# A change to a kernel

A Trainium2 kernel in raw Bass. Each change is traced through the code before it is run; then its result is given, and at the end why.

## The inputs

From the reference program:

~~~python
D_MODEL = 1024
BATCH = 1
SEQ = 512
DEPTH = 2
CHUNK = 64
Q_BLOCK = 128
RMS_EPS = 1e-6
ROPE_THETA = 500000.0
MLA_ROPE_THETA = 10000.0
MACARON_WEIGHT = 0.5
N_MOD = 9
D_FF = 2816
FOX_HEADS = 8
FOX_HD = 64
FOX_GATE_BIAS = 3.0
DSA_HEADS = 8
DSA_HD = 64
DSA_ROT = DSA_HD // 4
IDX_HEADS = 4
IDX_HD = 64
IDX_ROT = IDX_HD // 4
DSA_TOPK_MAX = 256
MLA_HEADS = 8
MLA_NOPE = 128
MLA_ROPE = 64
MLA_V = 128
MLA_Q_LORA = 384
MLA_KV_LORA = 256
MLA_DOWN = MLA_Q_LORA + MLA_KV_LORA + MLA_ROPE
HYB_SIZES = (FOX_HEADS * FOX_HD, FOX_HEADS * FOX_HD, FOX_HEADS * FOX_HD, FOX_HEADS,
             DSA_HEADS * DSA_HD, DSA_HEADS * DSA_HD, DSA_HEADS * DSA_HD,
             IDX_HEADS * IDX_HD, IDX_HEADS, IDX_HD)
HYB_IN = sum(HYB_SIZES)
HYB_OUT = FOX_HEADS * FOX_HD + DSA_HEADS * DSA_HD
N_EVEN = (DEPTH + 1) // 2
N_ODD = DEPTH // 2
D_FF_2 = 4 * D_MODEL
EPS = 1e-6
NEG_BIG = -1e30
M_HEADS = 4
M_DIM = D_MODEL // 16
M_WIDTH = M_HEADS * M_DIM
M_CONV = 4
M_CHUNK = 128
def setup_inputs(seed=0):
    out = dict(first_inputs(seed))
    for name, value in second_inputs(seed + 1).items():
        if name != "x":
            out[name + "_2"] = value
    return out
def setup_inputs(seed=0):
    import zlib
    import numpy as np
    out = dict(_drawn_inputs(seed))
    spreads = {}
    factors = {'norm_g': 5.083,
     'fox_b_f': 3.504,
     'mla_q_norm': 8.0,
     'mla_kv_norm': 8.0,
     'mlstm_norm_g_2': 8.0,
     'diff_q_norm_g_2': 7.515,
     'diff_k_norm_g_2': 7.57,
     'diff_subln_g_2': 4.37,
     'hgrn_lb_param_2': 3.283,
     'hgrn_norm_g_2': 8.0}
    for name, (base, spread) in spreads.items():
        noise = np.random.default_rng([zlib.crc32(name.encode()), seed]).standard_normal(out[name].shape)
        drawn = base * np.exp(spread * noise) if base else spread * noise
        out[name] = __import__('jax').numpy.asarray(drawn.astype(out[name].dtype))
    for name, factor in factors.items():
        out[name] = (out[name] * factor).astype(out[name].dtype)
    return out
~~~

## The kernel

This version passes the check below. Parts that the changes do not touch are left out, as marked.

~~~python
import math
from contextlib import ExitStack
import numpy as np
import concourse.bass as bass
from concourse import mybir
F32 = mybir.dt.float32
F32R = mybir.dt.float32r
I32 = mybir.dt.int32
U32 = mybir.dt.uint32
ALU = mybir.AluOpType
ACT = mybir.ActivationFunctionType
AX = mybir.AxisListType
P = 128
T = 512
NB = T // P
# ... lines 16 to 23 left out
TOPK = 128
NEG = -1e30
LOWEST = -3e38
RMS_EPS = 1e-6
FOX_H = 8
DSA_H = 8
# ... lines 30 to 54 left out
def slab_loop(eng, n, body, chains=(), unroll=RING, peel=None):
# ... lines 56 to 60 left out
    if turns >= 2:
        for ch, per in chains:
# ... lines 63 to 68 left out
        for ch, _ in chains:
# ... lines 70 to 76 left out
        self.it, self.per, self.base = None, 0, 0
    def enter(self, per):
        self.base, self.per = self.n, per
# ... lines 80 to 86 left out
        self.eng.wait_ge(self.sem, self.n if self.it is None else self.it * self.per + self.n)
class Place:
    def __init__(self, eng, sems):
        self.eng, self.sems = eng, sems
        self.slab = self.group = self.ada = 0
# ... lines 92 to 98 stand in the diff
        self.eng.wait_ge(self.sems(name), self.seen[name])
    def passed(self, name, n=1):
        self.seen[name] = self.seen.get(name, 0) + n
    def groups_taken(self):
        if self.group:
# ... lines 104 to 112 left out
FQ, FK, DQ, DK, IQ, IK, GT, FV, DV, DMASK = 0, 4, 8, 12, 16, 18, 19, 20, 24, 28
CQ, CKV, KR, QN, QR, KN, MV = 0, 3, 5, 6, 14, 18, 26
XQ, XK, XO, AQ, AK, HQ, HF, HG, GI, GF, XV, AV, HV, SP = 0, 2, 4, 6, 10, 14, 16, 18, 20, 21, 22, 24, 28, 30
def build(nc, x, small, consts, consts2, pos, adab, w, out):
    with ExitStack() as ctx:
        sems = {}
        def s(name):
            if name not in sems:
                sems[name] = ctx.enter_context(nc.semaphore(name))
            return sems[name]
# ... lines 123 to 128 left out
        def over(name, shape, base, chunk=0):
# ... lines 130 to 132 left out
        big = sb("big", [P, 32, T])
        wk = sb("wk", [P, 6, T])
        tabs = sb("tabs", [P, 4, T])
        ring = sb("ring", [P, RING, SLAB])
        S = sb("S", [P, 2, T])
        E = sb("E", [P, 4, T])
        ET = sb("ET", [P, 2, T])
# ... lines 140 to 148 left out
        rt = sb("rt", [P, T])
        rstd = sb("rstd", [P, T])
        sq = sb("sq", [P, 2, T])
        st = sb("st", [P, 64])
        stat = sb("stat", [P, 4, 4])
# ... lines 154 to 159 left out
        w_hi = over("w_hi", [P, 2, SLAB], "S")
# ... lines 161 to 165 left out
        LP = [ctx.enter_context(nc.psum_tensor(f"LP{i}", [P, 2, T], F32)) for i in range(2)]
        XB = [ctx.enter_context(nc.psum_tensor(f"XB{i}", [P, T], F32)) for i in range(4)]
        LPF = [t[:, :, :].rearrange("p a b -> p (a b)") for t in LP]
        rts, rstds = [rt[:, :], cst2[:, NCONST2:NCONST2 + T]], [rstd[:, :], cst2[:, NCONST2 + T:NCONST2 + 2 * T]]
        def cc(name, a=0, n=None):
            t, (o, wd) = (cst, COFF[name]) if name in COFF else (cst2, COFF2[name])
# ... lines 172 to 177 stand in the diff
            return sm[:, SOFF[name][0] + a:SOFF[name][0] + a + n]
        def blk(b):
            return slice(b * P, (b + 1) * P)
        def half(i):
            return slice(64 * (i % 2), 64 * (i % 2) + 64)
# ... lines 183 to 185 left out
        fv, dv = vals(FV, T), vals(DV, T)
        mv = [vals(MV + 2 * i, 256) for i in range(3)] + [tmpf[:, 0:1024].rearrange("p (t c) -> p t c", c=256)]
        xv, av, hv = vals(XV, 256), vals(AV, T), vals(HV, 256)
        def ffn_order(up, down, ada, more=0):
            return [(up + "a", FC // 2, DC * 256, ada, 1), (down + "a", DC, FC // 2 * P, more, 1),
                    (up + "b", FC // 2, DC * 256, ada, 1), (down + "b", DC, FC // 2 * P, 0, 1)]
        ORDER = ffn_order("gu00", "dn00", FC // 2, 2)
        ORDER += [("hyb", 10, DC * 256, 0, 1), ("hybv", 4, DC * 256, 0, 1), ("hybo", 4, DC * 256, 0, 0)]
# ... lines 194 to 197 left out
        for l in range(DEPTH):
            ORDER += [(f"in{l}", 11, DC * 256, 0, 1), (f"inv{l}", 4, DC * 256, 0, 1), (f"wo{l}", 4, DC * 256, 0, 0)]
            for part in "ab":
                ORDER += [(f"up{l}{part}", 8, DC * 256, 0, 1), (f"down{l}{part}", DC, 16 * P, 0, 1)]
        WIDTH = {name: (n, width, ada) for name, n, width, ada, _ in ORDER}
        CUT = {name for name, _, _, _, two in ORDER if two}
        CUT_SLABS, slabs = [], 0
        for name, n, width, _, two in ORDER:
            CUT_SLABS += [(slabs + k, width) for k in range(n if two else 0)]
            slabs += n
        def beside(pl, name):
            n, _, ada = WIDTH[name]
            return min(ada, N_ADA - (UP0 + 1) - pl.ada) if ada else 0
# ... lines 211 to 222 left out
        def _(sp):
# ... lines 224 to 232 left out
            def load_first(slab):
                name, _, width, _, _ = ORDER[0]
# ... lines 235 to 276 left out
        def _(pe):
            pl = Place(pe, s)
            def mm(o, lhsT, rhs, start=True, stop=True):
                return pe.matmul(o, lhsT=lhsT, rhs=rhs, start=start, stop=stop)
# ... lines 281 to 285 left out
            def linear(name, kind, src, after=None):
                n, width, _ = WIDTH[name]
# ... lines 288 to 332 left out
            def square_sum(n, weights):
                if pl.norm:
                    pe.wait_ge(s("rt_ready"), pl.norm)
                for c in range(n):
                    pe.wait_ge(s("sq_ready"), pl.sq + c + 1)
# ... lines 338 to 341 left out
            def square_sums(n, weights):
                for i in range(n) if isinstance(n, int) else n:
                    pe.wait_ge(s("rt_ready"), pl.norm - (i > 0))
                    pe.wait_ge(s("sq_ready"), pl.sq + 1)
                    mm(XB[i % 2][:, :], weights, sq[:, i % 2, :]).then_inc(s("sq_used"), 1)
                    pl.sq += 1
                    pl.norm += 1
            def total_sum():
# ... lines 350 to 354 left out
                mm(XB[0][:, :], cc("ones"), sq[:, (DC - 1) % 2, :], start=False).then_inc(s("total_ready"), 1)
# ... lines 356 to 386 left out
            def rotate(chunks, weights, ready=None):
                for i, c in enumerate(chunks):
                    if ready:
                        pl.got(ready)
                    if pl.rope + i >= 2:
                        pe.wait_ge(s("rope_done"), pl.rope + i - 1)
                    mm(XB[1 + (pl.rope + i) % 2][:, :], weights, big[:, c, :]).then_inc(s("rot_done"), 1)
                pl.rope += len(chunks)
            def attention(heads, score, val, hd, maps=1):
                per = P // hd
                n_units = heads * NB
                pl.groups_taken()
                if pl.rope:
                    pe.wait_ge(s("rope_done"), pl.rope)
                u0, p0, h0 = pl.unit, pl.prob, pl.head
                for n in range(n_units + 3):
                    if n < n_units:
                        hh, qb = divmod(n, NB)
                        for m in range(maps):
                            k = u0 + n * maps + m
                            if k >= 2:
                                pe.wait_ge(s("smax_done"), k - 1)
                            score(hh, m, qb, XB[k % 2]).then_inc(s("scores_done"), 1)
                    if 0 <= n - 2 < n_units:
                        i, qb = n - 2, (n - 2) % NB
                        k = p0 + i
                        if k >= 2:
                            pe.wait_ge(s("pt_done"), k - 1)
                        pe.wait_ge(s("probs_done"), k + 1)
                        src = wk[:, 4 + k % 2, :] if maps == 2 else E[:, k % 4, :]
                        for b in range(qb + 1):
                            last = pe.transpose(XB[2 + k % 2][:, blk(b)], src[:, blk(b)], cc("ident"))
                        last.then_inc(s("transposed"), 1)
                    if n >= 3:
                        i = n - 3
                        hh, qb = divmod(i, NB)
                        k, g = p0 + i, h0 + hh // per
                        if i % (per * NB) == 0 and g >= 2:
                            pe.wait_ge(s("o_taken"), g - 1)
                        pe.wait_ge(s("pt_done"), k + 1)
                        o = LP[0][half(hh) if per == 2 else slice(0, P), g % 2, blk(qb)]
                        for b in range(qb + 1):
                            last = mm(o, val(hh, b), ET[:, k % 2, blk(b)], start=b == 0, stop=b == qb)
                        last.then_inc(s("pv_done"), 1)
                pl.unit += n_units * maps
                pl.prob += n_units
                pl.head += heads // per
            pe.wait_ge(s("cond_ready"), 1)
            for a in range(UP0):
                o = XB[3][:, 2 * a:2 * a + 2]
                if a % 2 == 0:
                    wa = first_ada(pe, a)
                    for f in range(2):
                        for c in range(DC):
                            last = mm(o[:, f:f + 1], wa[:, c * 256 + f * P:c * 256 + f * P + P],
                                      csil[:, c:c + 1], start=c == 0, stop=c == DC - 1)
                else:
# ... lines 444 to 446 left out
                    for f in range(2):
                        last = mm(o[:, f:f + 1], ada_acc[:, f * P:(f + 1) * P], cc("ones", 0, 1))
# ... lines 449 to 452 left out
            ffn("gu00", "dn00")
            src = norm(u_hi1)
            linear("hyb", "fm", src)
            linear("hybv", "tm", src)
            rotate(list(range(DQ, DQ + 8)) + [IQ, IQ + 1, IK], cc("rot16"))
# ... lines 458 to 470 stand in the diff
                qb, i = n // IDX_H + 1, n % IDX_H
                if n >= 2:
                    pe.wait_ge(s("idx_relu"), n - 1)
                mm(XB[n % 2][:, 0:(qb + 1) * P], big[half(i), IQ + i // 2, blk(qb)],
# ... lines 475 to 486 stand in the diff
            ffn("gu10", "dn10")
            linear("mlad", "fm", norm(u_hi1))
            square_sum(3, cc("ones"))
            square_sum(2, cc("ones"))
            pl.got("latent_ready", 2)
# ... lines 492 to 494 left out
            rotate([KR] + list(range(QR, QR + 4)), cc("rot64"))
            def mla_score(hh, _, qb, bank):
                W = (qb + 1) * P
                mm(bank[:, 0:W], big[:, QN + hh, blk(qb)], big[:, KN + hh, 0:W], stop=False)
                return mm(bank[:, 0:W], big[half(hh), QR + hh // 2, blk(qb)], big[half(hh), KR, 0:W],
                          start=False)
            attention(MLA_H, mla_score, lambda hh, b: mv[hh // 2][:, b, blk(hh % 2)], P)
            pe.wait_ge(s("o_taken"), pl.head)
# ... lines 503 to 506 left out
            for l in range(DEPTH):
                src = norm(u_hi2)
                linear(f"in{l}", "fm", src)
                linear(f"inv{l}", "tm", src,
                       after=lambda k: square_sums(range(2 * k, 2 * k + 2), cc("blk64")))
# ... lines 512 to 533 left out
                for n in range(4 * NB + 1):
                    hh, b = divmod(n, NB)
                    if n < 4 * NB:
                        if b == 0:
                            if l * 4 + hh:
                                pe.wait_ge(s("g_taken"), l * 4 + hh)
                            mm(XB[0][:, :], cc("ident")[0:4, hh:hh + 1].to_broadcast([4, P]),
                               gate_row(slice(0, 4), 5)).then_inc(s("g_ready"), 1)
                        if u0 + n >= 2:
                            pe.wait_ge(s("ms_ready"), u0 + n - 1)
                        mm(XB[1 + n % 2][:, 0:T - b * P], big[half(hh), XK + hh // 2, blk(b)],
                           big[half(hh), XQ + hh // 2, b * P:T]).then_inc(s("mqk_done"), 1)
# ... lines 546 to 548 left out
                for cp in range(2):
                    if cp:
                        pl.got("em_taken")
                    mm(XB[3][:, :], cc("sel4", cp * P, P)[0:4, :], gate_row(slice(0, 4), 1)).then_inc(s("em_ready"), 1)
                    square_sum(1, cc("blk64"))
                pl.got("em_taken")
                for cp in range(2):
                    for step in range(10):
                        pl.got("z_ready")
                        for j in range(2):
# ... lines 559 to 562 left out
                            bank, z = XB[k % 4], E[r, step % 2, :]
# ... lines 564 to 595 left out
        def _(act):
            pl = Place(act, s)
            def f(o, i, fn, **kw):
                return act.activation(o, i, fn, **kw)
            def rms(srcs, size):
                for c, src in enumerate(srcs):
                    if pl.sq + c >= 2:
                        act.wait_ge(s("sq_used"), pl.sq + c - 1)
                    f(sq[:, c % 2, :], src, ACT.Square).then_inc(s("sq_ready"), 1)
                pl.sq += len(srcs)
                act.wait_ge(s("sq_used"), pl.sq)
                if pl.norm:
                    act.wait_ge(s("rstd_ready"), pl.norm)
                f(rt[:, :], XB[0][:, :], ACT.Sqrt, scale=1.0 / size, bias=cc("eps")).then_inc(s("rt_ready"), 1)
                pl.norm += 1
            def square_one(i, src):
                if pl.sq >= 2:
                    act.wait_ge(s("sq_used"), pl.sq - 1)
                f(sq[:, i % 2, :], src, ACT.Square).then_inc(s("sq_ready"), 1)
# ... lines 615 to 628 left out
            def high(q, it=0):
# ... lines 630 to 634 left out
                f(w_hi[:, q % 2, 0:width], ring[:, slot, 0:width], ACT.Copy).then_inc(s("w_high"), 1)
# ... lines 636 to 650 left out
            def high_input(dst, shift=None):
                for c in range(DC + 1):
# ... lines 653 to 657 left out
                    if c:
                        if shift is not None:
                            pl.got("u_shifted")
                        f(dst[:, c - 1, :], u[:, c - 1, :], ACT.Copy).then_inc(s("u_high"), 1)
                pl.tu += DC
            def hrms(per=1, cut_at=(7,), normed=False):
                if pl.norm:
                    act.wait_ge(s("total_ready"), pl.seen.get("total_ready", 0))
                for c in range(DC):
# ... lines 667 to 675 left out
                    f(sq[:, c % 2, :] if c else sqa, h[:, c, :], ACT.Square).then_inc(s("h_squared"), 1)
# ... lines 677 to 680 left out
                f(rt[:, :], XB[0][:, :], ACT.Sqrt, scale=1.0 / D, bias=cc("eps")).then_inc(s("rt_ready"), 1)
# ... lines 682 to 686 left out
            def ffn(l, j, up, down, per=1):
# ... lines 688 to 692 left out
                for part in "ab":
                    g0, s0 = pl.group, pl.slab
                    def silu(k, it):
                        act.wait_ge(s("lin_done"), at(s0 + k + 1, it, RING))
                        p = (g0 + k) % 2
                        f(tmp[:, p, 0:T], LP[p][:, 0, :], ACT.Silu).then_inc(s("silu_done"), 1)
# ... lines 699 to 702 left out
                    if up + part == "gu11a":
                        pl.got("lb_shifted")
                        f(st[:, 22:26], st[:, 18:22], ACT.Exp).then_inc(s("lb_exp"), 1)
                        pl.got("lam_dots")
                        f(st[:, 46:50], st[:, 42:46], ACT.Exp).then_inc(s("lam_exp"), 1)
# ... lines 708 to 710 left out
            def angles(first):
                for i in range(first, first + 2):
                    pl.got("ang_ready")
                    f(tabs[:, i, :], big[:, 26 + i % 2, :], ACT.Sin).then_inc(s("tab_ready"), 1)
            def attention(heads, scale, hd, maps=1):
                n_units = heads * NB
                u0, p0 = pl.unit, pl.prob
                for n in range(n_units + 2):
                    if n < n_units:
                        W = (n % NB + 1) * P
                        for m in range(maps):
                            k = u0 + n * maps + m
                            act.wait_ge(s("smax_done"), k + 1)
                            if maps == 2:
                                if p0 + n >= 2:
                                    act.wait_ge(s("probs_done"), p0 + n - 1)
                            elif p0 + n >= 4:
                                act.wait_ge(s("transposed"), p0 + n - 3)
                            e = (2 * (p0 + n) + m) % 4 if maps == 2 else (p0 + n) % 4
                            f(E[:, e, 0:W], S[:, k % 2, 0:W], ACT.Exp, scale=scale, bias=stat[:, k % 4, 0:1],
                              accum_out=stat[:, k % 4, 1:2]).then_inc(s("exp_done"), 1)
                    if n >= 2:
                        k = p0 + n - 2
                        W = ((n - 2) % NB + 1) * P
                        act.wait_ge(s("transposed"), k + 1)
                        if k >= 2:
                            act.wait_ge(s("pv_done"), k - 1)
# ... lines 738 to 743 stand in the diff
            act.wait_ge(s("x_in"), 16)
            ffn(0, 0, "gu00", "dn00")
            hrms()
            high_input(u_hi1, (3 * 1) * DC)
            high(pl.cut + 1)
            layer("hyb")
            layer("hybv", last=True)
            def log_sigmoid_parts(row):
                pl.got("gate_abs")
                r = slice(0, row)
                f(gate_row(r, 2), gate_row(r, 2), ACT.Exp, scale=-1.0).then_inc(s("scalar_chain"), 1)
                pl.got("scalar_chain")
                f(gate_row(r, 2), gate_row(r, 2), ACT.Ln, bias=1.0).then_inc(s("gate_ln"), 1)
            log_sigmoid_parts(8)
            for n in range(3 * IDX_H):
                act.wait_ge(s("idx_done"), n + 1)
                if n >= 2:
# ... lines 761 to 768 stand in the diff
            hrms()
            high_input(u_hi1, (N_MOD + 3 * 1) * DC)
            high(pl.cut + 1)
            layer("mlad", last=True)
# ... lines 773 to 778 left out
            attention(MLA_H, 192.0 ** -0.5, P)
# ... lines 780 to 783 left out
            for l in range(DEPTH):
# ... lines 785 to 809 left out
                act.wait_ge(s("o_taken"), 4 + 4 + 8 + 4 * (l + 1))
# ... lines 811 to 814 left out
                f(gate_row(slice(0, 4), 1), gate_row(slice(0, 4), 1), ACT.Exp, scale=-1.0).then_inc(s("em_rows"), 1)
                for n in range(4 * NB):
                    hh, b = divmod(n, NB)
                    pl.got("g_diag")
                    bias = tokw[:, 4 * b + hh:4 * b + hh + 1]
# ... lines 820 to 826 left out
                for cp in range(2):
                    f(big[:, HQ + cp, :], big[:, HQ + cp, :], ACT.Silu)
                    f(big[:, HG + cp, :], big[:, HG + cp, :], ACT.Silu)
                    f(wk[:, 4, :], big[:, HF + cp, :], ACT.Sigmoid, scale=-1.0).then_inc(s("scalar_chain"), 1)
# ... lines 831 to 834 left out
                    for step in range(1, 10):
# ... lines 836 to 838 left out
                        f(S[:, step % 2, :], wk[:, step % 2, :], ACT.Exp).then_inc(s("ex_ready"), 1)
# ... lines 840 to 855 left out
        def _(gp):
# ... lines 857 to 878 left out
            def low_hidden(n, per):
                g0, first = pl.group, pl.low
                pl.low += n // per
                def take(k, it):
                    p = (g0 + k) % 2
                    gp.wait_ge(s("h_high"), at(first + k + 1, it, RING))
                    a = k * per
                    hi, lo = (slice(c, c + per) if isinstance(it, int) else bass.ds(it * per * RING + c, per)
                              for c in (a, n + a))
                    src = tmp[:, p, (2 - per) * T:2 * T].rearrange("p (a b) -> p a b", a=per)
                    gp.tensor_tensor(big_r[:, lo, :], src, big_r[:, hi, :].bitcast(F32), ALU.subtract)\
                        .then_inc(s("h_cut"), 1)
                return take
            def squares(cut_at=(7,)):
                h0 = pl.seen.get("h_squared", 0)
                for c in range(1, DC):
# ... lines 895 to 902 left out
                    gp.tensor_tensor(sqa, sqa, sq[:, c % 2, :], ALU.add).then_inc(s("sq_added"), 1)
# ... lines 904 to 920 left out
            def turn(chunks, t):
                for i, c in enumerate(chunks):
# ... lines 923 to 926 left out
                    gp.tensor_tensor(S[:, k % 2, :], big[:, c, :], t, ALU.mult).then_inc(s("rope_cos"), 1)
# ... lines 928 to 972 left out
        def _(dve):
            pl = Place(dve, s)
            link = Chain(dve, s("vector_chain"))
            tt, ts, stt = dve.tensor_tensor, dve.tensor_scalar, dve.scalar_tensor_tensor
            def ada_acc_(a, it):
# ... lines 978 to 982 left out
                part = XB[2][:, 0:256]
# ... lines 984 to 996 left out
            def ada_take(a, it):
# ... lines 998 to 1002 left out
                tt(o, XB[3][:, 0:2], b, ALU.add).then_inc(s("ada_done"), 1)
            def take(name, body):
                n = WIDTH[name][0]
                n_ada = beside(pl, name)
                def one(k, it):
                    dve.wait_ge(s("lin_done"), at(pl.slab + k + 1, it, RING))
                    body(k, it, (pl.group + k) % 2)
                    if n_ada == n or k < n_ada:
                        ada_take(UP0 + pl.ada + k, it)
                        a = UP0 + 1 + pl.ada + k
                        if a < N_ADA or not isinstance(it, int):
                            ada_acc_(a, it)
                slab_loop(dve, n, one, chains=[(link, DC - 1)] if n_ada == n else (),
                          peel=4 if pl.slab == 0 else n_ada if 0 < n_ada < n else None)
                pl.slab += n
                pl.group += n
                pl.ada += n_ada
# ... lines 1020 to 1022 left out
            def root(i=0):
                dve.wait_ge(s("rt_ready"), pl.norm + 1)
                pl.norm += 1
                dve.reciprocal(rstds[i % 2], rts[i % 2]).then_inc(s("rstd_ready"), 1)
# ... lines 1027 to 1046 left out
            def cut_hidden(k, it, p, first, per, product):
# ... lines 1048 to 1052 left out
                ts(big_r[:, dyn(big, k, it, per, per), :], o, 1.0, None, ALU.mult).then_inc(s("h_high"), 1)
# ... lines 1054 to 1057 left out
            def position_table(i):
# ... lines 1059 to 1067 left out
                for freq, quarter in ((("invf16", 0), ("invf16", 1), ("invf64", 0), ("invf64", 1))[i],):
# ... lines 1069 to 1079 left out
                    ts(o, x1, 3.1415925, None, ALU.min).then_inc(s("ang_ready"), 1)
# ... lines 1081 to 1109 left out
            def ffn(l, j, up, down):
# ... lines 1111 to 1113 left out
                def add(k, it, p):
                    at_ = dyn(h, k, it, 1, 1)
                    o, g = h[:, at_, :], gate[:, at_]
                    stt(o, LP[p][:, 0:1, :], g, o, ALU.mult, ALU.add).then_inc(s(f"lin_taken{p}"), 1)
                for part in "ab":
                    take(up + part, hidden)
                    pl.silu += FC // 2
                    pl.low += FC // 2
                    if up + part == "gu10b":
                        ada_take(N_ADA - 1, 0)
                    if up + part == "gu11a":
                        second_block_constants()
                    if part == "a":
# ... lines 1127 to 1130 left out
                    take(down + part, add)
                    if up + part == "gu00a":
                        position_table(2)
                        position_table(3)
            def residual(l, j, name):
                mod_gate(l, j, 1.0)
                def add(k, it, p):
                    for i in range(2):
                        c = 2 * k + i
# ... lines 1140 to 1149 stand in the diff
                def body(k, it, p):
                    ts(dsts[k], LPF[p].rearrange("p (t c) -> p t c", c=256), 1.0, None, ALU.mult)\
                        .then_inc(s(f"lin_taken{p}"), 1)
                return body
            def turn(chunks, t):
                for i, c in enumerate(chunks):
                    k = pl.rope + i
                    dve.wait_ge(s("rot_done"), k + 1)
                    link(tt(wk[:, k % 2, :], t, XB[1 + k % 2][:, :], ALU.mult))
                    dve.wait_ge(s("rope_cos"), k + 1)
                    tt(big[:, c, :], wk[:, k % 2, :], S[:, k % 2, :], ALU.add).then_inc(s("rope_done"), 1)
                pl.rope += len(chunks)
                dve.wait_ge(s("rope_done"), pl.rope)
            def attention(heads, scale, hd, mask, dst, maps=1, lam=None, beside=None):
                per = P // hd
                n_units = heads * NB
                u0, p0, h0 = pl.unit, pl.prob, pl.head
                def out_of(g):
                    dve.wait_ge(s("pv_done"), p0 + (g + 1) * per * NB)
                    dve.tensor_copy(u[:, dst + g, :], LP[0][:, (h0 + g) % 2, :]).then_inc(s("o_taken"), 1)
                for n in range(n_units + 3):
                    if n < n_units:
                        qb = n % NB
                        W = (qb + 1) * P
                        for m in range(maps):
# ... lines 1175 to 1181 left out
                            ts(stat[:, k % 4, 0:1], stat[:, k % 4, 2:3], -scale, None, ALU.mult)\
                                .then_inc(s("smax_done"), 1)
                    if 1 <= n <= n_units:
                        i = n - 1
                        W = (i % NB + 1) * P
                        k = p0 + i
                        for m in range(maps):
                            q = u0 + i * maps + m
                            dve.wait_ge(s("exp_done"), q + 1)
                            link(dve.reciprocal(stat[:, q % 4, 3:4], stat[:, q % 4, 1:2]))
                        if maps == 1:
                            ts(E[:, k % 4, 0:W], E[:, k % 4, 0:W], stat[:, q % 4, 3:4], None, ALU.mult)\
                                .then_inc(s("probs_done"), 1)
                        else:
                            q0 = u0 + 2 * i
                            link(ts(stat[:, q % 4, 3:4], stat[:, q % 4, 3:4], lam, None, ALU.mult))
                            link(ts(wk[:, 3, 0:W], E[:, 2 * k % 4, 0:W], stat[:, q0 % 4, 3:4], None, ALU.mult))
                            if k >= 2:
                                dve.wait_ge(s("transposed"), k - 1)
                            stt(wk[:, 4 + k % 2, 0:W], E[:, (2 * k + 1) % 4, 0:W], stat[:, q % 4, 3:4],
                                wk[:, 3, 0:W], ALU.mult, ALU.add).then_inc(s("probs_done"), 1)
                    if beside and n < n_units:
                        beside(n)
                    if n >= 3 and (n - 2) % (per * NB) == 0:
                        out_of((n - 2) // (per * NB) - 1)
# ... lines 1207 to 1212 stand in the diff
                stt(gate_row(rows, 2), gate_row(rows, 0), -1.0, gate_row(rows, 0), ALU.mult, ALU.max).then_inc(s("gate_abs"), 1)
                pl.got("gate_ln")
                link(tt(gate_row(rows, 0), gate_row(rows, 1), gate_row(rows, 2), ALU.subtract))
            dve.wait_ge(s("small_in"), 16)
            dve.wait_ge(s("cond_ready"), 1)
# ... lines 1218 to 1220 left out
                ada_acc_(a, 0)
            dve.wait_ge(s("const_in"), 16)
            dve.wait_ge(s("bias_in"), 16)
            dve.wait_ge(s("ada_summed"), UP0)
            tt(mod[:, 0:2 * UP0], XB[3][:, 0:2 * UP0], modb[:, 0:2 * UP0], ALU.add).then_inc(s("ada_done"), UP0)
# ... lines 1226 to 1240 stand in the diff
                return cc("causal", T - W, W)
            def chunked(qb, W):
                return cc("chunk", T - W, W)
            def scores(qb):
                return wk[:, 2 + qb, 0:(qb + 1) * P]
            for qb in range(1, NB):
                W, sc = (qb + 1) * P, scores(qb)
                for i in range(IDX_H):
# ... lines 1249 to 1251 left out
                    if i == 0:
                        ins = ts(sc, S[:, n % 2, 0:W], iwc, None, ALU.mult)
                    else:
                        ins = stt(sc, S[:, n % 2, 0:W], iwc, sc, ALU.mult, ALU.add)
                    ins.then_inc(s("idx_used"), 1)
                    dve.wait_ge(s("idx_used"), n + 1)
                link(tt(sc, sc, chunked(qb, W), ALU.add))
            def select(r):
                qb, i = 1 + r // (TOPK // 8), r % (TOPK // 8)
                W, sc = (qb + 1) * P, scores(qb)
                work, eq = wk[:, 1, 0:W], wk[:, 2, 0:W]
                src = work if i else sc
                link(dve.max(st[:, 0:8], src))
                if i < TOPK // 8 - 1:
                    link(dve.match_replace(work, st[:, 0:8], src, LOWEST))
                    return
                thr = st[:, 7:8]
                link(ts(work, sc, thr, 0.0, ALU.is_gt, ALU.add, accum_out=st[:, 8:9]))
                link(ts(st[:, 9:10], st[:, 8:9], -1.0, float(TOPK), ALU.mult, ALU.add))
                link(ts(eq, sc, thr, None, ALU.is_equal))
# ... lines 1272 to 1286 stand in the diff
            mod_in(1, 1)
            take("mlad", plain(0))
            for c0, n, name in ((CQ, 3, "q_norm"), (CKV, 2, "kv_norm")):
                root()
                for c in range(n):
                    ins = stt(big[:, c0 + c, :], big[:, c0 + c, :], sp_(name, c), rstd[:, :], ALU.mult, ALU.mult)
                ins.then_inc(s("latent_ready"), 1)
                pl.got("latent_ready")
            take("mlaq", plain(QN))
            take("mlak", plain(KN))
            take("mlav", tokens(mv))
            turn([KR] + list(range(QR, QR + 4)), tabs[:, 2, :])
            attention(MLA_H, 192.0 ** -0.5, P, chunked, 0)
# ... lines 1300 to 1303 left out
            for l in range(DEPTH):
                init = 0.8 - 0.6 * math.exp(-0.3 * l)
                scale_in(u, sp_("norm1", l * DC, DC))
                take(f"in{l}", plain(0))
                pl.groups_taken()
                r4 = slice(0, 4)
# ... lines 1310 to 1355 left out
                for n in range(4 * NB + 1):
                    if n < 4 * NB:
                        hh, b = divmod(n, NB)
                        if b == 0:
                            pl.got("g_ready")
                            dve.tensor_copy(wk[:, hh % 2, :], XB[0][:, :]).then_inc(s("g_taken"), 1)
# ... lines 1362 to 1364 left out
                    if n:
                        i = n - 1
                        hh, b = divmod(i, NB)
                        W = T - b * P
# ... lines 1369 to 1375 left out
                for cp in range(2):
                    pl.got("em_ready")
                    dve.tensor_copy(wk[:, 2, :], XB[3][:, :]).then_inc(s("em_taken"), 1)
# ... lines 1379 to 1382 left out
                    tt(u[:, cp, :], wk[:, 3, :], LP[0][:, cp, :], ALU.mult).then_inc(s("m_mix"), 1)
# ... lines 1384 to 1387 left out
                for cp in range(2):
# ... lines 1389 to 1408 left out
                    for step in range(10):
                        if 1 <= step < 9:
                            exponents(step + 1)
                        for j in range(2):
                            k = (l * 2 + cp) * 20 + 2 * step + j
                            bank = XB[k % 4]
# ... lines 1415 to 1431 left out
                    dve.tensor_copy(u[:, 6 + cp, :], LP[0][:, cp, :]).then_inc(s("h_mix"), 1)
# ... lines 1433 to 1444 left out
                def add1(k, it, p):
                    o = h[:, dyn(h, k, it, 1, 1), :]
                    tt(o, o, LP[p][:, 0:1, :], ALU.add).then_inc(s(f"lin_taken{p}"), 1)
# ... lines 1448 to 1453 left out
def _const_table(lam):
# ... lines 1455 to 1465 left out
    for name, half in (("rot16", 8), ("rot64", 32)):
# ... lines 1467 to 1482 left out
        same = i[:, None] // (2 * b) == i[None, :] // (2 * b)
        lv.append((same & (i[:, None] // b % 2 == 0) & (i[None, :] // b % 2 == 1)) * 1.0)
    put("levels", np.concatenate(lv, 1))
    for name, rot, theta in (("invf16", 16, 500000.0), ("invf64", 64, 10000.0)):
        half = rot // 2
# ... lines 1488 to 1493 left out
    half = 8
# ... lines 1495 to 1504 left out
        for half in range(2):
# ... lines 1506 to 1516 left out
def kernel(**inp):
# ... lines 1518 to 1521 left out
    def put(name, v, at=0, rows=P):
# ... lines 1523 to 1541 left out
    W = {"ada": np.concatenate([_fm(a["ada_w"][l]) for l in range(DEPTH)])}
# ... lines 1543 to 1571 left out
        for i, part in enumerate("ab"):
# ... lines 1573 to 1595 left out
~~~

## The check

Each version is built for the chip and then run in the instruction-level simulator with its race detector on. The run must end, and the outputs must be finite and agree with the reference within bounds. A version can fail by a data race, a semaphore race, a deadlock, NaN or inf, wrong values, a read of memory that it has not written, or a refusal by the build. The simulator fills memory that was never written with NaN and refuses most reads of bytes that still belong to an earlier tile. The race detector takes semaphore waits and drains, with what follows from them, as order. Queue order serves between TensorE's matmuls and transposes, except in the row-tile case below; on another engine it does not order a compute instruction's write after an earlier compute instruction's read, whatever the distance. It also counts as data races, when nothing orders them, two engines on one PSUM bank and 32-partition quadrant, reads included; two matmuls from different row tiles of one tiling mode into one bank and quadrant; and two Pool instructions in which different Q7 cores both read or both write the same 16 partitions, the cores being counted from each operand's start partition. A wait on an engine's compute instruction covers its earlier compute instructions. Most reads of SBUF or PSUM bytes last written under another tensor's name are refused, padding included.

## Change 1, to the kernel above

~~~diff
--- before.py
+++ after.py
@@ -92,7 +92,7 @@
         self.cut = 0
         self.low = 0
         self.norm = self.sq = self.silu = self.tu = self.ur = 0
-        self.rope = self.unit = self.prob = self.head = 0
+        self.rope = self.unit = self.prob = self.head = self.duo = 0
         self.seen = {}
     def got(self, name, n=1):
         self.seen[name] = self.seen.get(name, 0) + n
@@ -172,6 +172,8 @@
             return t[:, o + a:o + (wd if n is None else a + n)]
         def gate_row(rows, i):
             return tmpf[rows, i * T:(i + 1) * T] if i < 4 else tabs[rows, i - 2, :]
+        def cum_tile(hh):
+            return u[:, 4 + hh, :] if hh < 4 else (rt[:, :], rstd[:, :], tabs[:, 0, :], tabs[:, 1, :])[hh - 4]
         def ones_row(rows, n=T):
             return cc("ones", 0, 1)[rows, :].to_broadcast([rows.stop - rows.start, n])
         def sp_(name, a=0, n=1):
@@ -458,13 +460,48 @@
             for b in range(NB):
                 last = mm(XB[3][:, 4 * b:4 * b + 4], big[32:36, GT, blk(b)], cc("ident")[32:36, 32:36])
             last.then_inc(s("iw_raw"), 1)
-            def fox_score(hh, _, qb, bank):
+            def fox_scores(g, qb, banks):
+                W, d = (qb + 1) * P, slice(qb * P, (qb + 1) * P)
+                for j in range(2):
+                    mm(banks[j][:, 0:W], big[half(j), FQ + g, blk(qb)], big[half(j), FK + g, 0:W], stop=False)
+                for j in range(2):
+                    mm(banks[j][:, d], cc("ident"), big[:, DMASK, P:2 * P], start=False)\
+                        .then_inc(s("duo_scores"), 1)
+            def dsa_scores(g, qb, banks):
                 W = (qb + 1) * P
-                r, o = half(hh), bank[:, 0:(qb + 1) * P]
-                mm(o, big[r, FQ + hh // 2, blk(qb)], big[r, FK + hh // 2, 0:W], stop=False)
-                one = cc("ident")[0:8, hh:hh + 1]
-                mm(o, gate_row(slice(0, 8), 3)[:, blk(qb)], one.to_broadcast([8, W]), start=False, stop=False)
-                return mm(o, one.to_broadcast([8, P]), gate_row(slice(0, 8), 0)[:, 0:W], start=False)
+                for j in range(2):
+                    mm(banks[j][:, 0:W], big[half(j), DQ + g, blk(qb)], big[half(j), DK + g, 0:W])\
+                        .then_inc(s("duo_scores"), 1)
+            def duo_attention(pairs, scores, val):
+                n_steps = pairs * NB
+                for n in range(n_steps + 3):
+                    if n < n_steps:
+                        k = pl.duo + n
+                        if k >= 2:
+                            pe.wait_ge(s("duo_max"), 2 * (k - 1))
+                        scores(n // NB, n % NB, XB[2 * (k % 2):2 * (k % 2) + 2])
+                    if 0 <= n - 2 < n_steps:
+                        k, qb = pl.duo + n - 2, (n - 2) % NB
+                        if k >= 1:
+                            pe.wait_ge(s("duo_pt"), k)
+                        pe.wait_ge(s("duo_probs"), 2 * (k + 1))
+                        for j in range(2):
+                            for b in range(qb + 1):
+                                last = pe.transpose(LP[1][:, j, blk(b)], E[:, 2 * (k % 2) + j, blk(b)], cc("ident"))
+                        last.then_inc(s("duo_transposed"), 1)
+                    if n >= 3:
+                        k, (g, qb) = pl.duo + n - 3, divmod(n - 3, NB)
+                        if qb == 0 and pl.head + g >= 2:
+                            pe.wait_ge(s("o_taken"), pl.head + g - 1)
+                        pe.wait_ge(s("duo_pt"), k + 1)
+                        pt = sq if k % 2 else ET
+                        for b in range(qb + 1):
+                            for j in range(2):
+                                last = mm(LP[0][half(j), (pl.head + g) % 2, blk(qb)], val(2 * g + j, b),
+                                          pt[:, j, blk(b)], start=b == 0, stop=b == qb)
+                        last.then_inc(s("pv_duo"), 1)
+                pl.duo += n_steps
+                pl.head += pairs
             pl.groups_taken()
             pe.wait_ge(s("rope_done"), pl.rope)
             for n in range(3 * IDX_H):
@@ -475,12 +512,14 @@
                    big[half(i), IK, 0:(qb + 1) * P]).then_inc(s("idx_done"), 1)
             pe.wait_ge(s("idx_relu"), 3 * IDX_H)
             pl.got("cum_ready")
-            attention(FOX_H, fox_score, lambda hh, b: fv[:, b, 64 * hh:64 * hh + 64], 64)
-            def dsa_score(hh, _, qb, bank):
-                r = half(hh)
-                return mm(bank[:, 0:(qb + 1) * P], big[r, DQ + hh // 2, blk(qb)],
-                          big[r, DK + hh // 2, 0:(qb + 1) * P])
-            attention(DSA_H, dsa_score, lambda hh, b: dv[:, b, 64 * hh:64 * hh + 64], 64)
+            for hh in range(FOX_H):
+                if hh >= 4:
+                    pe.wait_ge(s("cum_taken"), hh - 3)
+                mm(XB[hh % 4][:, :], cc("ident")[0:8, hh:hh + 1].to_broadcast([8, P]),
+                   gate_row(slice(0, 8), 1)).then_inc(s("cum_spread"), 1)
+            pe.wait_ge(s("cum_taken"), FOX_H)
+            duo_attention(FOX_H // 2, fox_scores, lambda hh, b: fv[:, b, 64 * hh:64 * hh + 64])
+            duo_attention(DSA_H // 2, dsa_scores, lambda hh, b: dv[:, b, 64 * hh:64 * hh + 64])
             pe.wait_ge(s("o_taken"), pl.head)
             linear("hybo", "fm", lambda c: u[:, c, :])
             ffn("gu01", "dn01")
@@ -738,6 +777,26 @@
                         f(ET[:, k % 2, 0:W], XB[2 + k % 2][:, 0:W], ACT.Copy).then_inc(s("pt_done"), 1)
                 pl.unit += n_units * maps
                 pl.prob += n_units
+            def duo_attention(pairs):
+                n_steps = pairs * NB
+                for n in range(n_steps + 2):
+                    if n < n_steps:
+                        k, W = pl.duo + n, (n % NB + 1) * P
+                        if k >= 2:
+                            act.wait_ge(s("duo_transposed"), k - 1)
+                        for j in range(2):
+                            e = 2 * (k % 2) + j
+                            act.wait_ge(s("duo_max"), 2 * k + j + 1)
+                            f(E[:, e, 0:W], S[:, j, 0:W], ACT.Exp, scale=-1.0, bias=stat[:, e, 0:1],
+                              accum_out=stat[:, e, 1:2]).then_inc(s("duo_exp"), 1)
+                    if n >= 2:
+                        k, W = pl.duo + n - 2, ((n - 2) % NB + 1) * P
+                        act.wait_ge(s("duo_transposed"), k + 1)
+                        if k >= 2:
+                            act.wait_ge(s("pv_duo"), k - 1)
+                        pt = sq if k % 2 else ET
+                        f(pt[:, :, 0:W], LP[1][:, :, 0:W], ACT.Copy).then_inc(s("duo_pt"), 1)
+                pl.duo += n_steps
             act.wait_ge(s("small_in"), 16)
             f(csil[:, :], sp_("cond", 0, DC), ACT.Silu).then_inc(s("cond_ready"), 1)
             act.wait_ge(s("early_in"), 16)
@@ -761,8 +820,11 @@
                     act.wait_ge(s("idx_used"), n - 1)
                 W = (n // IDX_H + 2) * P
                 f(S[:, n % 2, 0:W], XB[n % 2][:, 0:W], ACT.Relu, scale=0.125).then_inc(s("idx_relu"), 1)
-            attention(FOX_H, 0.125, 64)
-            attention(DSA_H, 0.125, 64)
+            for hh in range(FOX_H):
+                act.wait_ge(s("cum_spread"), hh + 1)
+                f(cum_tile(hh), XB[hh % 4][:, :], ACT.Copy).then_inc(s("cum_taken"), 1)
+            duo_attention(FOX_H // 2)
+            duo_attention(DSA_H // 2)
             skip("hybo")
             ffn(0, 2, "gu01", "dn01", 2)
             ffn(1, 0, "gu10", "dn10")
@@ -1140,10 +1202,11 @@
                         ins = stt(h[:, c, :], LP[p][:, i, :], gate[:, c:c + 1], h[:, c, :], ALU.mult, ALU.add)
                     ins.then_inc(s(f"lin_taken{p}"), 1)
                 take(name, add)
-            def plain(dst0):
+            def plain(dst0, scaled=(), scale=1.0):
                 def body(k, it, p):
                     ts(big[:, bass.ds(it * 2 * RING + 2 * k + dst0, 2) if not isinstance(it, int)
-                           else slice(dst0 + 2 * k, dst0 + 2 * k + 2), :], LP[p][:, :, :], 1.0, None, ALU.mult)\
+                           else slice(dst0 + 2 * k, dst0 + 2 * k + 2), :], LP[p][:, :, :],
+                       scale if k in scaled else 1.0, None, ALU.mult)\
                         .then_inc(s(f"lin_taken{p}"), 1)
                 return body
             def tokens(dsts):
@@ -1207,6 +1270,38 @@
                 pl.unit += n_units * maps
                 pl.prob += n_units
                 pl.head += heads // per
+            def duo_attention(pairs, bias, dst, beside=None):
+                n_steps = pairs * NB
+                def out_of(g):
+                    dve.wait_ge(s("pv_duo"), pl.duo + (g + 1) * NB)
+                    dve.tensor_copy(u[:, dst + g, :], LP[0][:, (pl.head + g) % 2, :]).then_inc(s("o_taken"), 1)
+                for n in range(n_steps + 3):
+                    if n < n_steps:
+                        k, (g, qb) = pl.duo + n, divmod(n, NB)
+                        W = (qb + 1) * P
+                        for j in range(2):
+                            e = 2 * (k % 2) + j
+                            dve.wait_ge(s("duo_scores"), 2 * k + j + 1)
+                            if k:
+                                dve.wait_ge(s("duo_exp"), 2 * (k - 1) + j + 1)
+                            dve.tensor_tensor_reduce(
+                                out=S[:, j, 0:W], in0=XB[e][:, 0:W], in1=bias(2 * g + j, qb, W), scale=1.0,
+                                scalar=-LOWEST, op0=ALU.add, op1=ALU.min, accum_out=stat[:, e, 0:1])\
+                                .then_inc(s("duo_max"), 1)
+                    if 1 <= n <= n_steps:
+                        k, W = pl.duo + n - 1, ((n - 1) % NB + 1) * P
+                        e = 2 * (k % 2)
+                        dve.wait_ge(s("duo_exp"), 2 * (k + 1))
+                        link(dve.reciprocal(stat[:, e:e + 2, 3:4], stat[:, e:e + 2, 1:2]))
+                        for j in range(2):
+                            ts(E[:, e + j, 0:W], E[:, e + j, 0:W], stat[:, e + j, 3:4], None, ALU.mult)\
+                                .then_inc(s("duo_probs"), 1)
+                    if beside and n < n_steps:
+                        beside(n)
+                    if n >= 3 and (n - 2) % NB == 0:
+                        out_of((n - 2) // NB - 1)
+                pl.duo += n_steps
+                pl.head += pairs
             def log_sigmoid(src, rows, bias):
                 link(ts(gate_row(rows, 0), src, bias, None, ALU.add))
                 link(ts(gate_row(rows, 1), gate_row(rows, 0), 0.0, None, ALU.min))
@@ -1226,15 +1321,15 @@
             ffn(0, 0, "gu00", "dn00")
             pl.got("tab_ready", 4)
             mod_in(0, 1)
-            take("hyb", plain(0))
+            take("hyb", plain(0, (2, 3), -0.125))
             take("hybv", tokens([fv[:, :, 0:256], fv[:, :, 256:512], dv[:, :, 0:256], dv[:, :, 256:512]]))
             turn(list(range(DQ, DQ + 8)) + [IQ, IQ + 1, IK], tabs[:, 0, :])
             r8 = slice(0, 8)
             log_sigmoid(big[0:8, GT, :], r8, sp_("foxb")[0:8, :])
-            link(dve.tensor_tensor_scan(gate_row(r8, 1), ones_row(r8), gate_row(r8, 0), 0.0,
-                                        ALU.mult, ALU.add))
-            link(ts(gate_row(r8, 3), gate_row(r8, 1), 8.0, None, ALU.mult))
-            ts(gate_row(r8, 0), gate_row(r8, 1), -8.0, None, ALU.mult).then_inc(s("cum_ready"), 1)
+            link(ts(big[:, DMASK, P:2 * P], cc("causal", T - P, P), -1.0, None, ALU.mult))
+            link(ts(big[:, DMASK, 0:P], cc("chunk", T - P, P), -1.0, None, ALU.mult))
+            dve.tensor_tensor_scan(gate_row(r8, 1), ones_row(r8), gate_row(r8, 0), 0.0,
+                                   ALU.mult, ALU.add).then_inc(s("cum_ready"), 1)
             pl.got("iw_raw")
             link(ts(tokw[:, :], XB[3][:, 0:16], 0.5, None, ALU.mult))
             def causal(qb, W):
@@ -1272,15 +1367,14 @@
                 link(dve.tensor_tensor_scan(sc, ones_row(slice(0, P), W), eq, 0.0, ALU.mult, ALU.add))
                 link(stt(sc, sc, st[:, 9:10], eq, ALU.is_le, ALU.mult))
                 link(tt(sc, sc, work, ALU.add))
-                link(ts(big[:, DMASK + qb, 0:W], sc, -NEG, NEG, ALU.mult, ALU.add))
-            rounds, units = (NB - 1) * TOPK // 8, FOX_H * NB
+                link(ts(big[:, DMASK + qb, 0:W], sc, NEG, -NEG, ALU.mult, ALU.add))
+            rounds, units = (NB - 1) * TOPK // 8, FOX_H // 2 * NB
             def select_beside(n):
                 for r in range(rounds * n // units, rounds * (n + 1) // units):
                     select(r)
-            attention(FOX_H, 0.125, 64, causal, 0, beside=select_beside)
-            def selected(qb, W):
-                return big[:, DMASK + qb, 0:W] if qb else chunked(0, P)
-            attention(DSA_H, 0.125, 64, selected, 4)
+            dve.wait_ge(s("cum_taken"), FOX_H)
+            duo_attention(FOX_H // 2, lambda hh, qb, W: cum_tile(hh)[:, 0:W], 0, beside=select_beside)
+            duo_attention(DSA_H // 2, lambda hh, qb, W: big[:, DMASK + qb, 0:W], 4)
             residual(0, 1, "hybo")
             ffn(0, 2, "gu01", "dn01")
             ffn(1, 0, "gu10", "dn10")
~~~

### Trace

1. The hunks in order.
- `Place` gains `duo`.
- `cum_tile` names `u[:,4..7]`, `rt`, `rstd`, `tabs[:,0]`, `tabs[:,1]`.
- PE: paired scores into XB0..3, transposes into both banks of LP[1], PV into LP[0], from `ET` or `sq`. New semaphores `duo_*`, `pv_duo`.
- PE: eight broadcasts into `XB[hh % 4]` (`cum_spread`, `cum_taken`); both `attention` calls replaced.
- ACT: `duo_attention`, then the eight copies into `cum_tile`.
- DVE `plain`: optional scale by `k`.
- DVE `duo_attention`: add, min-reduce into `S` and `stat`.
- DVE: `plain(0, (2, 3), -0.125)`; negated masks into `big[:, 28, 0:2P]`; `cum_ready` moves to the scan.
- DVE: `select` mask sign flipped, three rounds per step over 16 steps.

2. FOX arithmetic. With FK scaled, S = −0.125·q·k + cum_k + 1e30 on masked entries. The min m is stored, and `Exp, scale=-1.0, bias=m` gives exp(m − S) ≤ 1. The dropped cum_q is constant along a row and cancels. The `select` mask gives 1·NEG − NEG = 0 when kept and +1e30 otherwise. The signs agree.

3. Is DK scaled too? `dsa_scores` has no scale and the reduce has `scale=1.0`, so DSA needs chunks 12..15 (slabs 6, 7) multiplied by −0.125.
- Read as absolute slab numbers, `(2, 3)` reaches only chunks 4..7 (FK).
- In the loop form the address is `it * 2 * RING + 2 * k`. With RING = 4, `it` = 0 gives chunks 4..7 and `it` = 1 gives 12..15, exactly FK and DK. Slabs 8, 9 (IQ, IK, GT) stay unscaled.
- RING must be even, because `(pl.group + k) % 2` is fixed while `it` runs. Ten slabs at RING 4 make two turns, which meets `if turns >= 2`.
- RING's value and the default `peel` are in lines left out. The printed lines fit a correct scaling and do not prove it. The rotation is linear, so scaling before `turn` is harmless.

4. Broadcasts into XB0..3.
- XB0, XB1: `pe.wait_ge(s("idx_relu"), 3 * IDX_H)` precedes them.
- XB2: `rope_done` precedes them.
- XB3 is suspect, since DVE reads `XB[3][:, 0:16]` after `cum_ready` fires. Relu n = 11 waits `idx_used` ≥ 10, which DVE increments after that read, and PE waits `idx_relu` ≥ 12. The chain orders hh = 3.
- hh = 4 waits `cum_taken` ≥ 1 and hh = 7 waits ≥ 4. The scores wait for 8.

5. Writes into `cum_tile`. PE's reads of `u` are covered by `cum_spread`. DVE's reads of `rt`, `rstd` and `tabs[:,0]` precede the scan carrying `cum_ready`, which PE waits on. Pool's table read is covered by `rope_cos`, then `rope_done`. DVE reads only after `cum_taken` ≥ 8. DSA's `out_of(0)` overwrites `u[:,4]` after `pv_duo` ≥ 20, downstream of every FOX `duo_max`. The printed MLA `turn` uses `tabs[:,2]`; any later use of tables 0 and 1 is in lines left out.

6. `big[:, 28]`. Columns 128..255 are written under `link` before the scan, so `cum_ready` covers PE's read. DSA at qb = 0 reads columns 0..127 only, also written. Chunks 29..31 are finished by rounds 15, 31 and 47, all inside FOX, each linked.

7. Score banks. Step k uses banks 2(k%2) + j. k = 2 waits `duo_max` ≥ 2, both reads of step 0; k = 31 waits 60, step 29. Row tile j always writes bank j of the pair, so two 64-row tiles never share a bank. The mask matmul is a 128-row one, another tiling mode, and adds on columns whose bits the first matmul set. DVE waits 2k+j+1 before reading its bank. The Trainium skill, "TensorE: Matmul & The Clock Gate", states that matmuls end in program order, so the count identifies the bank.

8. `S`, `E`, `stat`.
- `S[:, j]` is rewritten after `duo_exp` ≥ 2(k−1)+j+1, the previous Exp on it. At k = 0 DVE has already waited `idx_used` 12.
- `E[e]` and `stat[e,1]` at k = 2 wait `duo_transposed` ≥ 1, which follows `duo_probs` 2 and the reciprocal.
- `stat[e,3]` waits `duo_exp` ≥ 2(k+1); that Exp followed the transposes of k−2.
- `w_hi` overlays `S`, yet every read here covers 0:W just written under its own name.

9. LP[1] and `pt`. Transposes of step k wait `duo_pt` ≥ k, the copy of k−1. The copy waits `duo_transposed` ≥ k+1 and `pv_duo` ≥ k−1, the last reader of the same `ET` or `sq`. `pl.groups_taken()` earlier released LP[1]. The waits before `hrms` next writes `sq` are left out.

10. LP[0]. Two groups interleave in one bank, j = 0 on partitions 0..63 and j = 1 on 64..127, both with `start` at b = 0. The Trainium skill, "PSUM — Partial Sum Buffer", warns that a second first matmul clears another group's bits in the same bank and quadrant, while different quadrants are independent. These quadrants differ. Both matmuls contract over 128 rows. g = 2 waits `o_taken` ≥ 1; DSA g = 0 (head 4) waits ≥ 3. DVE copies a bank only after its four steps, while PE writes the other.

11. Progress, trip n = 6. PE scores need `duo_max` 10 (DVE trip 4). Transposes of step 4 need `duo_pt` 4 (ACT trip 5) and `duo_probs` 10 (DVE trip 5). PV of step 3 needs `duo_pt` 4 and gives `pv_duo` 4, which `out_of(0)` awaits at the end of DVE trip 6. ACT's Exp 6 needs `duo_transposed` 5, from this PE trip. No cycle forms. The last `out_of(3)` falls at n = 18, inside `range(19)`.

12. Removed calls. `unit` and `prob` stay 0 on PE, ACT and DVE alike, so MLA starts from empty `smax_done`, `transposed` and `pv_done`. `head` reaches 8, and `o_taken` still counts 4+4, matching `4 + 4 + 8`. The dropped `groups_taken` and `rope_done` waits stand just above the index loop.

13. Operands. The reduce takes one PSUM input and one SBUF input, both from partition 0, with fp32 outputs. No memory is added. On `tensor_tensor_reduce` with min, the Trainium skill does not say.

14. Weighing. No certain fault appears. The leading possible fault is wrong values, should `(2, 3)` miss DK or tables 0 and 1 be needed later; a builder refusal of the reduce ranks next. The riskiest new access is the broadcast into XB3, closed by `pe.wait_ge(s("idx_relu"), 3 * IDX_H)` through `idx_used`. The version is expected to pass.

Verdict before the run: it passes the check (chance of passing: 64 in 100).

### Result

The version passed the check. It also gave the right result on a Trainium2 chip.

## Why change 1 passed

A near version failed with a data race:

~~~text
PsumBankConflict: PSUM bank conflict (core 0): PE WRITE(XB0) and the earlier PE WRITE(XB0) both use PSUM bank 4, partitions 0-31, and nothing orders them: the earlier instruction is PE instruction #2610 and engine PE is only synchronized with PE instructions through #2607. PSUM collision: two Tensor Engine matmuls from different row tiles (stationary operands at SBUF partitions 0 and 64, tiling mode 64x128) write the same PSUM bank quadrant (partitions 0-127 and 0-127) without ordering. The PE array runs different row tiles of one tiling mode concurrently; on trn2 this is NRT error 1004 (PSUM_COLLISION) at 4 or more fp32 columns per matmul and silently wrong sums at 1-2 columns.
[cut]
~~~

From that version to this one:

~~~diff
--- before.py
+++ after.py
@@ -465,11 +465,7 @@
                 for j in range(2):
                     mm(banks[j][:, 0:W], big[half(j), FQ + g, blk(qb)], big[half(j), FK + g, 0:W], stop=False)
-                for part in range(2):
-                    for j in range(2):
-                        r = half(part + j)
-                        last = mm(banks[j][:, d], cc("ident")[r, :], big[r, DMASK, P:2 * P], start=False,
-                                  stop=part == 1)
-                        if part:
-                            last.then_inc(s("duo_scores"), 1)
+                for j in range(2):
+                    mm(banks[j][:, d], cc("ident"), big[:, DMASK, P:2 * P], start=False)\
+                        .then_inc(s("duo_scores"), 1)
             def dsa_scores(g, qb, banks):
                 W = (qb + 1) * P
~~~

The most fragile place is the paired score banks, where two 64-row tiles run side by side on TensorE. The deciding rule comes from the message, and the Trainium skill, "PSUM — Partial Sum Buffer", agrees: matmuls from different row tiles of one tiling mode must not write one bank and quadrant unordered.

Two things in the code satisfy it. `half(j)` always writes `banks[j]`, so partitions 0..63 feed XB0 or XB2 and partitions 64..127 feed XB1 or XB3. The mask is added by one 128-row matmul, `mm(banks[j][:, d], cc("ident"), big[:, DMASK, P:2 * P], start=False)`, which is not a 64x128 row tile.

The near version split that mask matmul with `r = half(part + j)`. At part 1, j = 0, the stationary operand `cc("ident")[r, :]` starts at partition 64 and writes XB0, which the tile at partition 0 had just written with no wait between them. This matches the message: XB0, stationary operands at partitions 0 and 64, mode 64x128. The earlier instruction, #2610, is likely the part 0 mask matmul or the score matmul for j = 0. For these 128 columns the message predicts error 1004 on trn2; no chip run of the near version is shown. The passing form was also right on a chip.

The trace in hindsight. Step 7 decided it: row tile j keeps to bank j, and the mask matmul spans 128 rows, exactly the line the near version broke.

Step 3 rested on a guessed RING of 4 and on the left-out `slab_loop` and `peel`. Step 5 (later use of `tabs[:,0]`, `tabs[:,1]`) and step 9 (waits before `hrms` rewrites `sq`) rested on left-out lines.

The result settles the doubts of step 14. The outputs agree with the reference, so DSA's keys are scaled and nothing needed is lost by overwriting the two tables. The build accepts `tensor_tensor_reduce` with `op1=ALU.min`. The detector reported no race on `sq`.

To carry over. When 64-row matmuls of two heads are issued side by side, list for each PSUM bank the start partition of every stationary operand that writes it, added mask matmuls included. Two different row tiles of one tiling mode in one bank and quadrant need a semaphore wait or an explicit drain between them, or separate banks.
